# A change to a kernel

A Trainium2 kernel in Tile. Each change is traced through the code before it is run; then its result is given, and at the end why.

## The inputs

From the reference program:

~~~python
D_MODEL = 2048
BATCH = 1
SEQ = 256
DEPTH = 1
PLE_DIM = 256
R_HEADS = 16
R_HEAD = 64
R_WIDTH = R_HEADS * R_HEAD
DECAY_LORA = 64
AAA_LORA = 64
GATE_LORA = 160
R_GN_EPS = 64e-5
RWKV_COLS = 3 * R_WIDTH + DECAY_LORA + AAA_LORA + GATE_LORA
M_HEADS = 8
M_QK = 64
M_V = 128
M_WIDTH = M_HEADS * M_V
CONV_K = 4
CHUNK = 128
M_NORM_EPS = 1e-6
MLSTM_COLS = 2 * M_HEADS * M_QK + 2 * M_WIDTH + 2 * M_HEADS
GATE_COLS = 2 * D_MODEL
IN_COLS = RWKV_COLS + MLSTM_COLS + GATE_COLS
N_GROUPS = 4
EXPERTS_PER_GROUP = 8
N_EXPERTS = N_GROUPS * EXPERTS_PER_GROUP
TOP_K = 2
D_EXPERT = 512
MOE_BLOCK = 128
LN_EPS = 1e-5
ALPHA = (2 * DEPTH) ** 0.25
BETA = (8 * DEPTH) ** -0.25
kernel_name = 'hybrid_rwkv7_mlstm_hmoe_block'
F32 = jnp.float32
~~~

The reference program's inputs, by name, type and shape:

~~~text
x: float32 [1, 256, 2048]
p: float32 [1, 1, 256, 256]
w_in: float32 [1, 2048, 10544]
mu_shift: float32 [1, 3360]
w0: float32 [1, 1024]
w_w2: float32 [1, 64, 1024]
a0: float32 [1, 1024]
w_a2: float32 [1, 64, 1024]
w_g2: float32 [1, 160, 1024]
k_k: float32 [1, 1024]
k_a: float32 [1, 1024]
r_k: float32 [1, 16, 64]
lnx_w: float32 [1, 1024]
lnx_b: float32 [1, 1024]
conv_w: float32 [1, 4, 1024]
conv_b: float32 [1, 1024]
i_bias: float32 [1, 8]
f_bias: float32 [1, 8]
mh_w: float32 [1, 1024]
b_gate: float32 [1, 4096]
w_br: float32 [1, 1024, 2048]
w_bm: float32 [1, 1024, 2048]
w_out: float32 [1, 2048, 2048]
ln1_w: float32 [1, 2048]
ln1_b: float32 [1, 2048]
w_rg: float32 [1, 2048, 4]
b_rg: float32 [1, 4]
w_re: float32 [1, 2048, 32]
b_re: float32 [1, 32]
w_gate: float32 [1, 32, 2048, 512]
w_up: float32 [1, 32, 2048, 512]
w_down: float32 [1, 32, 512, 2048]
w_pg: float32 [1, 2048, 2048]
w_ple: float32 [1, 256, 2048]
ln2_w: float32 [1, 2048]
ln2_b: float32 [1, 2048]
~~~

## The kernel

This version passes the check below. Parts that the changes do not touch are left out, as marked.

~~~python
import math
from contextlib import ExitStack
import numpy as np
import concourse.bass as bass
import concourse.tile as tile
from concourse import mybir
from concourse._compat import with_exitstack
FT = mybir.dt.float32
FR = mybir.dt.float32r
I32 = mybir.dt.int32
AF = mybir.ActivationFunctionType
OP = mybir.AluOpType
AX = mybir.AxisListType
ENG = mybir.EngineType
D = 2048
T = 256
NE = 32
ALPHA = 2.0 ** 0.25
CDEC = math.exp(-0.5)
_VEC = {}
_n = 0
for _name, _w in (("mu_r", 8), ("mu_k", 8), ("mu_v", 8), ("mu_l", 3), ("w0", 8), ("a0", 8), ("k_k", 8),
# ... lines 23 to 26 left out
NVEC = _n
_CST = {}
# ... lines 29 to 34 left out
NCST = _n
# ... lines 36 to 39 left out
    def put(name, a):
        c[:, _CST[name]:_CST[name] + a.shape[1]] = a
# ... lines 42 to 59 left out
def _selectors():
    s = np.zeros((8, 8, 128), np.float32)
    for h in range(8):
        s[h, h, :] = 1.0
    return s.reshape(8, 1024)
PG_AT = (-1, 1, 4, 8, 10, 12, 14, 16, 18, 20)
NPG = 206
AHEAD = 4
PLE_K = (6, 8, 8, 8)
LN2_POOL = (1, 3, 5, 7)
HOOK_GU, HOOK_LN, HOOK_IT = (-10, -5, 1, 7), 12, 17
Y_M1, Y_TG = (0, 1), (0, 1)
Y_PRO = (1, 1, 1, 2, 1, 1, 2, 2, 1, 1, 1, 1, 1, 2, 1, 2)
def _carve(t, off, *dims, p0=0, p1=128):
    n = int(np.prod(dims))
    ap = t[p0:p1, off:off + n]
    if len(dims) > 1:
        names = "abcde"[:len(dims)]
        ap = ap.rearrange("p (%s) -> p %s" % (" ".join(names), " ".join(names)),
                          **{m: d for m, d in zip(names, dims)})
    return ap
@with_exitstack
def hybrid_block(ctx: ExitStack, tc: tile.TileContext, xt, xp, vec, cst, sel8, rows, ln1c, pt, w_lora, w_rkv, w_qk,
# ... lines 83 to 85 left out
    pe, act, dve, pool, sp = nc.tensor, nc.scalar, nc.vector, nc.gpsimd, nc.sync
    mm = pe.matmul
    sb = ctx.enter_context(tc.tile_pool(name="sb", bufs=1))
    ps = ctx.enter_context(tc.tile_pool(name="ps", bufs=1, space=bass.MemoryType.PSUM))
    ctx.enter_context(tc.manual_schedule())
    def dump(name, ap):
        if dbg is not None and name in dbg:
            sp.dma_start(dbg[name], ap)
    def bank2():
        return ps.tile([128, 2, 512], FT, name="dps", tag="d", bufs=2)
    def bank():
        return ps.tile([128, 512], FT, name="mps", tag="m", bufs=4)
    def big(i, dt=FT):
        return sb.tile([128, 4096], dt, name=f"B{i}", tag=f"B{i}")
    B = [big(i, FR if i in (2, 7, 8, 9) else FT) for i in range(12)]
    M = sb.tile([128, 1024], FT, name="M")
    C = sb.tile([128, NCST], FT, name="C")
    V = sb.tile([128, NVEC], FT, name="V")
    V1 = sb.tile([128, 35], FT, name="V1")
    sm = sb.tile([128, 160], FT, name="sm")
    def passing(dt=FT):
        return sb.tile([128, 1280], dt, name="R", tag="R")
    R0 = passing()
    def cst_(name, w=None, o=0):
        return C[:, _CST[name] + o:_CST[name] + o + (w or 128)]
    def v_(name, i):
        return V[:, _VEC[name] + i:_VEC[name] + i + 1]
    ident = cst_("ident")
# ... lines 114 to 136 left out
    def unit(kind, srcs, nk, ncol, mv, evac):
        u = len(units)
        units.append((kind, nk, ncol, mv, evac))
        for k in range(0, nk, 2):
            loads.append([s[:, k:k + 2, :] for s in srcs])
            subs.extend([(u, k, len(loads) - 1), (u, k + 1, len(loads) - 1)])
    def issue(n):
        while state["dma"] < min(n, len(loads)):
            i = state["dma"]
            o = 0
            for s in loads[i]:
                w = s.shape[-1]
                sp.dma_start(wraw[i % 4][:, :, o:o + w], s)
                o += w
            state["dma"] += 1
            if i in between:
                between[i]()
    def split(n):
        while state["split"] < min(n, len(subs)):
            i = state["split"]
            u, k, d = subs[i]
            ncol = units[u][2]
            src, h = wraw[d % 4][:, k % 2, :ncol], wh[i % 4][:, :ncol]
            act.activation(h, src, AF.Copy)
            dve.tensor_tensor(wl[i % 4][:, :ncol], src, h.bitcast(FT), op=OP.subtract)
            if k % 2 == 1:
                issue(d + 5)
            state["split"] += 1
    mixers, evacs = [], []
    clock = {"wait": 0}
    def empty(n=1, every=False):
        while n and evacs:
            try:
                next(evacs[0])
                n -= 1
            except StopIteration:
                evacs.pop(0)
        assert n or not evacs or not every
# ... lines 175 to 190 left out
    def drain():
        empty(100, True)
        while mixers:
            try:
                next(mixers[0])
            except StopIteration:
                mixers.pop(0)
# ... lines 198 to 245 left out
    Q = _carve(F1, 1548, 2, 256)
    Kp = _carve(F1, 2060, 2, 256)
    PR = _carve(K1, 0, 2, 2, 2, 128)
# ... lines 249 to 252 left out
    QK = _carve(K1, 3072, 2, 256)
# ... lines 254 to 257 left out
    BA = _carve(K2, 0, 2, 4, 4, 128)
    TG = _carve(K0, 0, 2, 4, 2, 64)
# ... lines 260 to 268 left out
    def shift_mix(dst, src, mu, omu):
        act.activation(dst, src, AF.Identity, bias=0.0, scale=omu)
        dve.scalar_tensor_tensor(dst[:, 1:], src[:, :255], mu, dst[:, 1:], op0=OP.mult, op1=OP.add)
    def chunk_of(p_, c):
        return p_[:, c // 2, (c % 2) * 256:(c % 2) * 256 + 256]
    def vm(name, i):
        return v_(name, i), V1[:, _VEC[name] + i:_VEC[name] + i + 1]
    def evac_lora(p_):
        mu, omu = vm("mu_l", 0)
        shift_mix(zl, chunk_of(p_, 0), mu, omu)
        mu, omu = vm("mu_l", 1)
        shift_mix(zg0, chunk_of(p_, 1), mu, omu)
        mu, omu = vm("mu_l", 2)
        shift_mix(zg1, chunk_of(p_, 2)[:32], mu[:32], omu[:32])
        act.activation(igfg, chunk_of(p_, 2), AF.Copy)
        yield
        act.activation(zl[:64], zl[:64], AF.Tanh)
        act.activation(zg0, zg0, AF.Sigmoid)
        act.activation(zg1, zg1, AF.Sigmoid)
    def evac_rk(g):
        def f(p_):
            while free["zr"] < g - 1:
                yield
            for c in range(2):
                shift_mix(zr[:, c], chunk_of(p_, c), *vm("mu_r", 2 * g + c))
                yield
                shift_mix(zk[:, c], chunk_of(p_, 2 + c), *vm("mu_k", 2 * g + c))
                yield
            if g:
                mixers.append(rwkv(g))
        return f
    def evac_v(g):
        def f(p_):
            while free["zv"] < g - 1:
                yield
            for c in range(4):
                shift_mix(zv[:, c // 2, c % 2], chunk_of(p_, c), *vm("mu_v", 2 * g + c))
                yield
            if g == 0:
                mixers.append(rwkv(0))
        return f
    def pairs(out_, lhsT, rhs):
        for i in range(2):
            r = slice(64 * i, 64 * i + 64)
            mm(out_[r], lhsT[r], rhs[r], start=True, stop=True)
# ... lines 314 to 319 left out
        pw, pa, pg = bank(), bank(), bank()
# ... lines 321 to 346 left out
        dve.tensor_tensor(cs, cs, mid.to_broadcast([128, 4, 129]), op=OP.subtract)
# ... lines 348 to 385 left out
        for tb in range(2):
# ... lines 387 to 400 left out
        for tb in range(2):
# ... lines 402 to 456 left out
        for tb in range(2):
# ... lines 458 to 465 left out
        for tb in range(2):
# ... lines 467 to 522 left out
        py = bank()
# ... lines 524 to 535 left out
        dve.tensor_tensor(lo_, yT, hi.bitcast(FT), op=OP.subtract)
        free["y"] = g
        yield 1
    def norm(ys, tb):
        n = len(ys)
        for q, y in enumerate(ys):
            m = mean[:, tb, q::n]
            dve.tensor_reduce(m, y, axis=AX.X, op=OP.add)
            dve.tensor_scalar(m, m, -1.0 / 64, None, op0=OP.mult)
            dve.tensor_tensor(yN[:, tb, q::n], y, m[:, :, None].to_broadcast([128, 4 // n, 64]), op=OP.add)
        act.activation(ysq[:, tb], yN[:, tb], AF.Square)
        dve.tensor_reduce(rstd[:, tb], ysq[:, tb], axis=AX.X, op=OP.add)
        act.activation(rstd[:, tb], rstd[:, tb], AF.Sqrt, scale=1.0 / 64, bias=eps_r)
        dve.reciprocal(rstd[:, tb], rstd[:, tb])
        dve.tensor_tensor(yN[:, tb], yN[:, tb], rstd[:, tb, :, None].to_broadcast([128, 4, 64]), op=OP.mult)
# ... lines 551 to 568 left out
    sel = _carve(K1, 768, 8, 128, p1=8)
# ... lines 570 to 578 left out
        def f(p_):
            while free["zr"] < 3:
                yield
            for c in range(4):
                src, d, i = chunk_of(p_, c), dst[:, c], 4 * w + c
                act.activation(d, src, AF.Identity, scale=v_("cw3", i), bias=v_("conv_b", i))
                for j in range(1, 4):
                    dve.scalar_tensor_tensor(d[:, j:], src[:, :256 - j], v_("cw%d" % (3 - j), i), d[:, j:],
                                             op0=OP.mult, op1=OP.add)
                yield
            act.activation(sgq, dst, AF.Sigmoid)
            dve.scalar_tensor_tensor(dst, dst, 1.0 if w == 0 else 0.125, sgq, op0=OP.mult, op1=OP.mult)
        return f
    def evac_mv(w):
        def f(p_):
            while free["Q"] < 3:
                yield
            for tb in range(2):
                act.activation(vm_[:, tb, 4 * w:4 * w + 4, :128], p_[:, tb].rearrange("p (h n) -> p h n", h=4),
                               AF.Copy)
                yield
            if w == 0:
                pool.memset(vm_[:, :, :, 128:129], 1.0)
            else:
                mixers.append(mlstm())
        return f
    def evac_o(w):
        def f(p_):
            for b in range(2):
                act.activation(so[:, 4 * w + 2 * b:4 * w + 2 * b + 2].rearrange("p c t -> p (c t)"), p_[:, b],
                               AF.Sigmoid)
                yield
            free["o"] = w
        return f
    def mlstm():
# ... lines 614 to 619 left out
        for tb in range(2):
            pe.transpose(pc[:, tb * 128:tb * 128 + 128], igfg[:, tb * 128:tb * 128 + 128], ident)
        for tb in range(2):
# ... lines 623 to 644 left out
        for tb in range(2):
# ... lines 646 to 650 left out
        for tb in range(2):
# ... lines 652 to 657 left out
        held = {}
        def scores(h):
            c, n = h // 2, slice(64 * (h % 2), 64 * (h % 2) + 64)
            e = ew[h % 2]
            p0 = bank()
            held[h] = [p0]
            mm(p0[:, 256:], sel[:, h, :], Mrow, start=True, stop=True)
            mm(p0[:, :256], kT[n, c, :128], qT[n, c, :], start=True, stop=True)
            dve.tensor_scalar(e[:, :256], p0[:, 256:], gcol[:, 0, h:h + 1], 0.0, op0=OP.add, op1=OP.min)
            dve.tensor_scalar(e[:, 256:], p0[:, 384:], gcol[:, 1, h:h + 1], 0.0, op0=OP.add, op1=OP.min)
            act.activation(e, e, AF.Exp)
        def scores_late(h):
            c, n = h // 2, slice(64 * (h % 2), 64 * (h % 2) + 64)
            held[h].append(bank())
            mm(held[h][1][:, :128], kT[n, c, 128:], qT[n, c, 128:], start=True, stop=True)
        def finish(h):
            e = ew[h % 2]
            p0, p1 = held[h]
            ed = e.rearrange("p (a b) -> p a b", b=128)
            dve.tensor_tensor(ed[:, ::2, :], ed[:, ::2, :], cst_("tri")[:, None, :].to_broadcast([128, 2, 128]),
                              op=OP.mult)
            dve.tensor_tensor(e[:, :256], e[:, :256], p0[:, :256], op=OP.mult)
            dve.tensor_tensor(e[:, 256:], e[:, 256:], p1[:, :128], op=OP.mult)
        def values(h):
            e = ew[h % 2]
            pn = held[h][1][:, 128:386]
            mm(pn[:, :129], e[:, :128], vm_[:, 0, h, :], start=True, stop=True)
            mm(pn[:, 129:], e[:, 128:256], vm_[:, 0, h, :], start=True, stop=False)
            mm(pn[:, 129:], e[:, 256:], vm_[:, 1, h, :], start=False, stop=True)
            pn2 = pn.rearrange("p (s n) -> p s n", s=2)
            dve.scalar_tensor_tensor(den[:, :, None], pn2[:, :, 128:129], -1.0, mcol[:, :, h:h + 1], op0=OP.mult,
                                     op1=OP.max)
            dve.tensor_tensor(den[:, :, None], den[:, :, None], pn2[:, :, 128:129], op=OP.max)
            dve.reciprocal(den, den)
        def copy_out(h):
            pn2 = held.pop(h)[1][:, 128:386].rearrange("p (s n) -> p s n", s=2)
            for tb in range(2):
                act.activation(hN[:, tb, h, :], pn2[:, tb, :128], AF.Copy, scale=den[:, tb:tb + 1])
        def spread(h):
            for tb in range(2):
                dve.bn_stats(hst, hN[:, tb, h, :])
                dve.bn_aggr(hmv[:, tb, h], hst)
# ... lines 700 to 722 left out
        for h2 in range(5):
# ... lines 724 to 733 left out
            for j in range(2):
                for tb in range(2):
                    pe.transpose(py[:, j * 256 + tb * 128:j * 256 + tb * 128 + 128], hN[:, tb, 2 * h2 + j, :],
                                 ident)
            for j in range(2):
                h = 2 * h2 + j
                dve.scalar_tensor_tensor(yTm[:, j], py[:, j * 256:j * 256 + 256], v_("mh_w", h), so[:, h],
                                         op0=OP.mult, op1=OP.mult)
            hi, lo_ = ymh[:, 2 * h2:2 * h2 + 2], yml[:, 2 * h2:2 * h2 + 2]
            act.activation(hi, yTm, AF.Copy)
            dve.tensor_tensor(lo_, yTm, hi.bitcast(FT), op=OP.subtract)
            yield 1
    def evac_gate(u):
        def f(p_):
            for c in range(4):
                i = 4 * u + c
                act.activation(gates[i // 16][:, i % 16], chunk_of(p_, c), AF.Sigmoid, bias=v_("b_gate", i))
                yield
        return f
    fl = lambda a: a.rearrange("p c t -> p (c t)")
    ym, mix, xa = [], [], []
    def evac_br(u):
        def f(p_):
            for b in range(2):
                gt = fl(gates[0][:, 4 * u + 2 * b:4 * u + 2 * b + 2])
                dve.tensor_tensor(gt, gt, p_[:, b], op=OP.mult)
                yield
        return f
    def evac_bm(u):
        def f(p_):
            if u == 0:
                mix.extend(_carve(big(i, FR), 0, 16, 256) for i in (4, 5))
            for b in range(2):
                i = 4 * u + 2 * b
# ... lines 768 to 772 left out
                hi = fl(mix[0][:, i:i + 2])
                act.activation(hi, gr, AF.Copy)
                dve.tensor_tensor(fl(mix[1][:, i:i + 2]), gr, hi.bitcast(FT), op=OP.subtract)
                yield
        return f
    stats = _carve(sm, 16, 2, 4, 6)
    def evac_out(u):
        def f(p_):
            x1, xres = xa
            for tb in range(2):
                o = slice(512 * u, 512 * u + 512)
                dve.scalar_tensor_tensor(x1[:, tb, o], xres[:, tb, o], ALPHA, p_[:, tb], op0=OP.mult,
                                         op1=OP.add)
                dve.bn_stats(stats[:, tb, u], x1[:, tb, o])
                yield
        return f
    wg_ = [None] * 12
    def place(i):
        if wg_[i] is None:
            wg_[i] = big(i)
        return wg_[i]
    def expert(e):
        return 8 * (e % 4) + e // 4
    QS = (2, 1, 0, 3)
    gus = [(e, q) for e in range(NE) for q in QS]
    gu_free = [0, 1, 2, 3]
    gu_at, gu_place = {}, {}
    def load_gu(n=8):
        while n and gu_free and len(gu_at) < len(gus):
            n -= 1
            e, q = gus[len(gu_at)]
            gu_place[e, q] = gu_free.pop(0)
            w = gu_at[e, q] = place(gu_place[e, q])
            for j, src in enumerate((w_gate, w_up)):
                s = src[expert(e)].rearrange("(p k) f -> p (k f)", k=16)
                sp.dma_start(w[:, j * 2048:j * 2048 + 2048], s[:, q * 2048:q * 2048 + 2048])
    ring = []
    for e in range(NE):
        ring += [("pg", PG_AT.index(e - 1), 0)] if e - 1 in PG_AT else []
        ring += [("dn", e, 0), ("dn", e, 1)]
    loaded = [0]
    def item(*key):
        return place((10, 5, 6, 7)[ring.index(key) % 4])
    def load_items(n):
        for kind, e, q in ring[loaded[0]:loaded[0] + n]:
            w = item(kind, e, q)
            if kind == "dn":
                s = w_down[expert(e)].rearrange("(c p) n -> p c n", p=128)
                w = w.rearrange("p (c n) -> p c n", c=2)
                for c in range(2) if e == NE - 1 else (slice(0, 2),):
                    sp.dma_start(w[:, c], s[:, 2 * q:2 * q + 2][:, c])
            else:
                sp.dma_start(w[:, :18 * NPG], w_pg[e])
        loaded[0] += n
    lnr = _carve(B[11], 0, 2, 2048)
    lnc = _carve(sm, 128, 2, 16)
    def load_lnr():
        sp.dma_start(sm[:, 128:160], ln1c)
        for i in range(2):
            sp.dma_start(lnr[:, i], rows[i:i + 1, :].to_broadcast([128, 2048]))
    xm = (xh, xl)
    def u_rk(g):
        unit("T", [w_rkv[0, g], w_rkv[1, g]], 16, 512, xm, evac_rk(g))
    def u_v(g):
        unit("T", [w_rkv[2, g], w_rkv[2, g + 1]], 16, 512, xm, evac_v(g))
    def u_gt(*us):
        for u in us:
            unit("T", [w_gt[u]], 16, 512, xm, evac_gate(u))
# ... lines 841 to 855 left out
    for w in range(2):
        unit("T", [w_o[w]], 16, 512, xm, evac_o(w))
    n_in = len(units)
    for u in range(4):
        unit("T", [w_br[u]], 8, 512, (yrh, yrl), evac_br(u))
    n_br = len(units)
    for u in range(4):
        unit("T", [w_bm[u]], 8, 512, ym, evac_bm(u))
    n_bm = len(units)
    n_ld = len(loads)
    for u in range(4):
        unit("N", [w_out[u]], 16, 512, mix, evac_out(u))
# ... lines 868 to 871 left out
    for q in range(4):
        sp.dma_start(xraw[:, 4 * q:4 * q + 4], xt[:, 4 * q:4 * q + 4])
        if q < 3:
            issue(q + 1)
        if q == 0:
            sp.dma_start(V, vec)
    sp.dma_start(C, cst)
    pool.dma_start(lwt, lw[0])
    pool.dma_start(lg1t, lg1[0])
    pool.dma_start(ifbt.rearrange("p w h -> p (w h)"), ifb.to_broadcast([128, 16]))
    def vec_ready():
        pool.memset(Gf.rearrange("p a b c -> p (a b c)"), 0.0)
        dve.tensor_scalar(V1[:, :27], V[:, :27], -1.0, 1.0, op0=OP.mult, op1=OP.add)
        dve.tensor_scalar(V1[:, 27:], V[:, _VEC["k_a"]:_VEC["k_a"] + 8], -1.0, 1.0, op0=OP.mult, op1=OP.add)
    def part_x(q):
        s = slice(4 * q, 4 * q + 4)
        act.activation(xh[:, s], xraw[:, s], AF.Copy)
        dve.tensor_tensor(xl[:, s], xraw[:, s], xh[:, s].bitcast(FT), op=OP.subtract)
    part_x(0)
    at_step.update({1: lambda: part_x(1), 4: lambda: part_x(2), 8: lambda: part_x(3), 10: vec_ready})
    pool.memset(resets, 1.0)
    pool.memset(resets[:, :, 0:1], 0.0)
    pool.memset(BA.rearrange("p a b c d -> p (a b c d)"), 0.0)
    run(n_in)
    run(n_br)
    drain()
    rw = passing()
    wrt = _carve(rw, 0, 16, 36)
    brt = _carve(rw, 576, 36)
    ptT = _carve(M, 256, 2, 256)
    sp.dma_start(wrt, w_rt)
    sp.dma_start(ptT, pt)
    sp.dma_start(brt, b_rt.to_broadcast([128, 36]))
    run(n_bm)
    x1 = _carve(big(8), 0, 2, 2048)
    acc = _carve(big(9), 0, 2, 2048)
    xa.extend((x1, acc))
    for tb in range(2):
        sp.dma_start(acc[:, tb], xp[tb * 128:tb * 128 + 128, :])
    run(len(units))
    empty(100, True)
    load_items(3)
    mv = sm[:, 8:12].rearrange("p (s w) -> p s w", s=2)
    nmu = sm[:, 15:16]
    for tb in range(2):
# ... lines 917 to 919 left out
        if tb == 0:
            dve.scalar_tensor_tensor(nmu, mv[:, 0, 0:1], -1.0, mv[:, 0, 1:2], op0=OP.mult, op1=OP.mult)
    x1T = _carve(big(4), 0, 16, 256)
    plt = bank()
    for q in range(4):
        o = slice(512 * q, 512 * q + 512)
        act.activation(x1[:, 0, o], x1[:, 0, o], AF.Identity, scale=mv[:, 0, 1:2], bias=nmu)
        dve.tensor_scalar(x1[:, 1, o], x1[:, 1, o], mv[:, 1, 0:1], mv[:, 1, 1:2], op0=OP.subtract, op1=OP.mult)
    def logits(k):
        j = k % 4
        for i in range(2):
            mm(plt[32 * j:32 * j + 32, 256 * i:256 * i + 256], wrt[:, k, 4 * i:4 * i + 32], x1T[:, k, :],
               start=k < 4 and i == 0, stop=k >= 12 and i == 1)
    for q in range(4):
        for half in range(2):
            pt_ = bank()
            for j in range(2):
                k = 4 * q + 2 * half + j
                for tb in range(2):
                    pe.transpose(pt_[:, j * 256 + tb * 128:j * 256 + tb * 128 + 128],
                                 x1[:, tb, k * 128:k * 128 + 128], ident)
            for j in range(2):
                k = 4 * q + 2 * half + j
# ... lines 943 to 948 left out
        for tb in range(2):
# ... lines 950 to 960 left out
    for tb in range(2):
# ... lines 962 to 964 left out
    for tb in range(2):
        act.activation(acc[:, tb].rearrange("t (p k) -> t k p", k=16),
                       x1[:, tb].rearrange("t (k p) -> t k p", k=16), AF.Copy, scale=ALPHA)
    def ple(u, pp=None):
        n = min(NPG, D - NPG * u)
        o = slice(NPG * u, NPG * u + n)
        w, wp = (_carve(item("pg", u, 0), *a) for a in ((0, 16, NPG), (16 * NPG, 2, NPG)))
        halves = lambda b: b.rearrange("p (s n) -> p s n", s=2)[:, :, :n]
        pd = bank2() if u else None
        pp = halves(pd[:, 0] if u else pp)
        k0 = 0
        for k1 in PLE_K * (u == 0) + (16,):
            for k in range(k0, k1):
                for tb in range(2):
                    mm(pp[:, tb], x1T[:, k, tb * 128:tb * 128 + 128], w[:, k, :n], start=k == 0 and tb == 0,
                       stop=k == 15 and tb == 1)
            k0 = k1
            if k1 < 16:
                yield
        pq = halves(pd[:, 1] if u else bank())
        for tb in range(2):
            for k in range(2):
                mm(pq[:, tb], ptT[:, k, tb * 128:tb * 128 + 128], wp[:, k, :n], start=k == 0 and tb == 0,
                   stop=k == 1 and tb == 1)
        load_items(1)
        sg = _carve(passing(), 0, 2, NPG)[:, :, :n]
        act.activation(sg, pp, AF.Sigmoid)
        dve.tensor_tensor(sg, sg, pq, op=OP.mult)
        dve.tensor_tensor(acc[:, :, o], acc[:, :, o], sg, op=OP.add)
# ... lines 994 to 998 left out
    def rt(*dims):
        n = int(np.prod(dims))
        a = _carve(M, ro[0], *dims)
        ro[0] += n
        return a
# ... lines 1004 to 1006 left out
    def first_max(src, n, top, sel_):
        tmp = rt(2, n)
        t1 = rt(2, 1)
        dve.tensor_reduce(top, src, axis=AX.X, op=OP.max)
        dve.tensor_tensor(tmp, src, top.to_broadcast([128, 2, n]), op=OP.is_equal)
        dve.tensor_tensor(tmp, tmp, cst_("io32", n)[:, None, :].to_broadcast([128, 2, n]), op=OP.mult)
        dve.tensor_reduce(t1, tmp, axis=AX.X, op=OP.min)
        dve.tensor_tensor(sel_, tmp, t1.to_broadcast([128, 2, n]), op=OP.is_equal)
# ... lines 1015 to 1028 left out
    wts, rnk = (sb.tile([128, 2, 4, 8], FT, name=n) for n in ("wts", "rnk"))
# ... lines 1030 to 1046 left out
    cnt = sb.tile([1, 32], I32, name="cnt")
# ... lines 1048 to 1050 left out
    def expert_weights():
        dve.tensor_reduce(gw, eg, axis=AX.X, op=OP.add)
        dve.reciprocal(gw, gw)
        dve.tensor_scalar(w1, ee, 1.0, None, op0=OP.add)
        dve.reciprocal(w1, w1)
        dve.tensor_tensor(w1, w1, gw, op=OP.mult)
        dve.tensor_tensor(w2, w1, ee, op=OP.mult)
        dve.tensor_tensor(s1, s1, w1.to_broadcast([128, 2, 8]), op=OP.mult)
        dve.tensor_tensor(s2, s2, w2.to_broadcast([128, 2, 8]), op=OP.mult)
        dve.tensor_tensor(wt12, s1, s2, op=OP.add)
        dve.tensor_tensor(wts, tall(wt12), wide(gsel), op=OP.mult)
    xg = _carve(B[11], 0, 16, 128)
    yq = _carve(B[11], 2048, 2048)
    OH = _carve(M, 0, 2, 128)
    hb = _carve(M, 768, 128)
# ... lines 1066 to 1068 left out
    xgo = [_carve(C, _CST[n], 16, 32) for n in ("eye64", "tris")]
    hbo = [_carve(sm, 32, 128), _carve(V, 0, 128)]
    def gather(oh, dst, n):
        for k0 in range(0, 16, 4):
            pf = bank().rearrange("p (k s) -> p k s", k=4)[:, :, :n]
            for k in range(4):
                kc = k0 + k
                for tb in range(2):
                    mm(pf[:, k, :], x1[:, tb, kc * 128:kc * 128 + 128], oh[:, tb, :], start=tb == 0, stop=tb == 1)
            act.activation(dst[:, k0:k0 + 4, :], pf, AF.Copy)
    def hot_quad(e0):
        dve.tensor_tensor(OH.rearrange("p s (e n) -> p s e n", e=4),
                          rnk[:, :, :, e0 // 4, None].to_broadcast([128, 2, 4, 32]),
                          cst_("io32", 32)[:, None, None, :].to_broadcast([128, 2, 4, 32]), op=OP.is_equal)
    def gather_quad(e0, lo=0):
        gather(OH[:, :, lo:], xg[:, :, lo:], 128 - lo)
        dve.tensor_tensor(OH.rearrange("p s (e n) -> p s e n", e=4), OH.rearrange("p s (e n) -> p s e n", e=4),
                          wts[:, :, :, e0 // 4, None].to_broadcast([128, 2, 4, 32]), op=OP.mult)
    def up_part(e, q, xs, pu):
        w = _carve(gu_at[e, q], 0, 2, 4, 512)
        for k in range(4):
            for j in range(4):
                mm(pu[32 * j:32 * j + 32].rearrange("p (a f) -> p a f", a=2), xs[:, 4 * q + k, :],
                   w[:, :, k, 128 * j:128 * j + 128], start=q == QS[0] and k == 0,
                   stop=q == QS[-1] and k == 3)
    def glu(pu, dst):
        act.activation(dst, pu[:, :128], AF.Sigmoid)
        dve.tensor_tensor(dst, dst, pu[:, :128], op=OP.mult)
        dve.tensor_tensor(dst, dst, pu[:, 128:256], op=OP.mult)
    def turn_h(h):
        ph = bank()
        pe.transpose(ph[:, :128], h, ident)
        act.activation(h, ph[:, :128], AF.Copy)
        return h
    def down(e, hT_, pd=None, cs=range(4)):
        pd = bank() if pd is None else pd
        for c in cs:
            w = _carve(item("dn", e, c // 2), 0, 2, 2048)
            for j in range(4):
                mm(pd[32 * j:32 * j + 32, :], hT_[:, 32 * c:32 * c + 32], w[:, c % 2, 512 * j:512 * j + 512],
                   start=c == 0, stop=c == 3)
        return pd
    def weights(sw, swt):
        pw = bank()
        for tb in range(2):
            pe.transpose(pw[:, tb * 128:tb * 128 + 128], sw[:, tb, :], ident)
        act.activation(swt, pw[:, :256], AF.Copy)
        return pw
    def scatter():
        SWT = _carve(passing(), 0, 256)
        weights(OH, SWT)
        yield
        for j in range(4):
            pt_, o = bank2(), slice(512 * j, 512 * j + 512)
            for tb in range(2):
                mm(pt_[:, tb, :], SWT[:, tb * 128:tb * 128 + 128], yq[:, o], start=True, stop=True)
            dve.tensor_tensor(acc[:, :, o], acc[:, :, o], pt_, op=OP.add)
    def hot(dst, e, base, n, ranks=None):
        ranks = rnk[:, :, e % 4, e // 4] if ranks is None else ranks
        dve.tensor_scalar(rsh, ranks, float(-base), None, op0=OP.add)
        for tb in range(2):
            dve.tensor_scalar(dst[:, tb, :].rearrange("p (j n) -> p j n", j=n),
                              cst_("io32", 32)[:, None, :].to_broadcast([128, n, 32]), rsh[:, tb:tb + 1], None,
                              op0=OP.is_equal)
    def pick(oh, src=None, yo=None):
        src = x1 if src is None else src
        yo = _carve(passing(), 0, 512) if yo is None else yo
        pz = bank()
        for tb in range(2):
            for j in range(4):
                mm(pz[32 * j:32 * j + 32, :], oh[:, tb, :], src[:, tb, 512 * j:512 * j + 512], start=tb == 0,
                   stop=tb == 1)
        act.activation(yo, pz, AF.Copy)
        return yo
    def turn(yo, dst):
        pz = bank()
        for i in range(4):
            pe.transpose(pz[:, 128 * i:128 * i + 128], yo[:, 128 * i:128 * i + 128], ident)
        act.activation(dst.rearrange("p (j i) s -> p i j s", i=4),
                       pz.rearrange("p (i j s) -> p i j s", i=4, s=32), AF.Copy)
    def gather_over(e, base, dst):
        hot(OHo, e, base, 1)
        turn(pick(OHo), dst)
    def weights_over(e, base, r):
        oh = _carve(r, 512, 2, 128)
        hot(oh, e, base, 4)
        oh = oh.bitcast(FT)
        pw = weights(oh, _carve(r, 1024, 256))
        for tb in range(2):
            mm(pw[:, 256:257], oh[:, tb, :], wts[:, tb, e % 4, e // 4:e // 4 + 1], start=tb == 0, stop=tb == 1)
        dve.tensor_copy(wsl, pw[:, 256:257])
    def scatter_over(pd, r, zs):
        yh, yl, oht = _carve(r, 0, 512), _carve(r, 512, 512), _carve(r, 1024, 256)
        act.activation(yh, pd, AF.Copy, scale=wsl)
        dve.scalar_tensor_tensor(yl, pd, wsl, yh.bitcast(FT), op0=OP.mult, op1=OP.subtract)
        for tb in range(2):
            pz = [bank() if z is None else z for z in zs[4 * tb:4 * tb + 4]]
            for y in (yh, yl):
                for j, z in enumerate(pz):
                    q = slice(32 * j, 32 * j + 32)
                    mm(z, oht[q, tb * 128:tb * 128 + 128], y[q], start=y is yh, stop=y is yl)
            for j, z in enumerate(pz):
                o = slice(512 * j, 512 * j + 512)
                dve.tensor_tensor(acc[:, tb, o], acc[:, tb, o], z, op=OP.add)
    def block_over(e, base, h):
        r = passing(FR)
        pd = down(e, turn_h(h))
        weights_over(e, base, r)
        scatter_over(pd, r, [None] * 8)
    def rest(e, c0, base):
        if base < T:
            with tc.If(c0 > base):
                gather_over(e, base, xgo[0])
                pu = bank()
                for q in QS:
                    up_part(e, q, xgo[0], pu[:, :256])
                glu(pu, hbo[0])
                block_over(e, base, hbo[0])
                rest(e, c0, base + 32)
    def count(e):
        return nc.values_load(cnt[0:1, expert(e):expert(e) + 1], min_val=0, max_val=256,
                              skip_runtime_bounds_check_because="a count of 256 tokens")
    lr = _carve(yq, 0, 512)
    lsel = _carve(yq, 512, 4, 128)
    lsel4 = _carve(yq, 1024, 128)
    same = _carve(yq, 1152, 128)
    full, wrow, idx = V1[:, 1:3], V1[:, 3:4], V1[:, 4:5].bitcast(I32)
    mvj, dj, sj, mrow, rrow, stj = V1[:, 5:7], V1[:, 7:8], V1[:, 8:9], V1[:, 9:10], V1[:, 10:11], V1[:, 11:17]
    def last_ready():
        for i in range(2):
            n = slice(32 * i, 32 * i + 4)
            sp.dma_start(lr[n], rows[2 + i:3 + i, :].rearrange("o (j n) -> (o j) n", j=4))
            dve.tensor_copy(lsel[n], ident[n, n, None].to_broadcast([4, 4, 128]))
            dve.tensor_copy(lsel4[n].rearrange("p (j n) -> p j n", j=4), ident[n, n, None].to_broadcast([4, 4, 32]))
        dve.tensor_copy(same.rearrange("p (j n) -> p j n", j=4),
                        cst_("eye32", 32)[:, None, :].to_broadcast([128, 4, 32]))
        own = rnk[:, :, (NE - 1) % 4, (NE - 1) // 4]
        dve.tensor_scalar(full, cst_("tok", 2), cnt_l, None, op0=OP.add)
        dve.scalar_tensor_tensor(full, own, -2.0, full, op0=OP.mult, op1=OP.add)
        dve.scalar_tensor_tensor(full, own, 0.0, full, op0=OP.is_ge, op1=OP.mult)
        dve.tensor_tensor(full, full, own, op=OP.add)
    def spread_rows(ln2, lj):
        for i in range(2):
            n = slice(32 * i, 32 * i + 4)
            for j in range(4):
                pz = bank()
                mm(pz, lsel[n, j, :], lr[n], start=True, stop=True)
                act.activation(ln2[:, i, 512 * j:512 * j + 512], pz, AF.Copy)
            pz = bank()
            mm(pz, lsel4[n], lr[n], start=True, stop=True)
            act.activation(lj[:, i], pz, AF.Copy)
    def norm_all(ln2, ob):
        for tb in range(2):
            for u in range(4):
                dve.bn_stats(stats[:, tb, u], acc[:, tb, 512 * u:512 * u + 512])
            dve.bn_aggr(mv[:, tb], stats[:, tb])
            act.activation(mv[:, tb, 1:2], mv[:, tb, 1:2], AF.Sqrt, bias=eps_l)
            dve.reciprocal(mv[:, tb, 1:2], mv[:, tb, 1:2])
            for u in range(4):
                o = slice(512 * u, 512 * u + 512)
                a, z = acc[:, tb, o], ob[:, tb, o]
                dve.scalar_tensor_tensor(z, a, mv[:, tb, 0:1], ln2[:, 0, o], op0=OP.subtract, op1=OP.mult)
                if 4 * tb + u in LN2_POOL:
                    act.activation(z, z, AF.Copy, scale=mv[:, tb, 1:2])
                    pool.tensor_tensor(z, z, ln2[:, 1, o], op=OP.add)
                else:
                    dve.scalar_tensor_tensor(z, z, mv[:, tb, 1:2], ln2[:, 1, o], op0=OP.mult, op1=OP.add)
            sp.dma_start(out[tb * 128:tb * 128 + 128, :], ob[:, tb])
    def rows_ready(base, w):
        oh = _carve(w, 1536, 2, 128)
        hot(oh, NE - 1, base, 4, full)
        pick(oh[:, :, :32], acc, _carve(w, 1024, 512))
        pw = bank()
        for tb in range(2):
            mm(pw[:, :1], oh[:, tb, :], wts[:, tb, (NE - 1) % 4, (NE - 1) // 4, None], start=tb == 0, stop=tb == 1)
        for tb in range(2):
            mm(pw[:, 1:2], oh[:, tb, :], cst_("row4", 1, tb), start=tb == 0, stop=tb == 1)
        dve.tensor_copy(wrow, pw[:, :1])
        dve.tensor_tensor(idx, pw[:, 1:2], cst_("tile", 1), op=OP.add)
    def rows_out(pd, w):
        lj, a, z = _carve(w, 0, 2, 512), _carve(w, 1024, 512), _carve(w, 1792, 512)
        dve.scalar_tensor_tensor(z, pd, wrow, a, op0=OP.mult, op1=OP.add)
        dve.bn_stats(stj, z)
        dve.bn_aggr(mvj, stj)
        pz = bank()
        mm(pz[:, :1], same, mvj[:, :1], start=True, stop=True)
        dve.scalar_tensor_tensor(dj, pz[:, :1], -0.25, mvj[:, :1], op0=OP.mult, op1=OP.add)
        dve.scalar_tensor_tensor(sj, dj, dj, mvj[:, 1:2], op0=OP.mult, op1=OP.add)
        mm(pz[:, 1:2], same, sj, start=True, stop=True)
        dve.tensor_scalar(mrow, pz[:, :1], 0.25, None, op0=OP.mult)
        act.activation(rrow, pz[:, 1:2], AF.Sqrt, scale=0.25, bias=eps_l)
        dve.scalar_tensor_tensor(z, z, mrow, lj[:, 0], op0=OP.subtract, op1=OP.mult)
        dve.reciprocal(rrow, rrow)
        dve.scalar_tensor_tensor(z, z, rrow, lj[:, 1], op0=OP.mult, op1=OP.add)
        pool.indirect_dma_start(out=out.rearrange("t (j n) -> (t j) n", j=4),
                                out_offset=bass.IndirectOffsetOnAxis(ap=idx, axis=0), in_=z, in_offset=None)
    hot_quad(0)
    yo = pick(OH[:, :, :32])
    c0 = count(0)
    next(ple0)
    turn(yo, xg[:, :, :32])
    next(ple0)
    expert_weights()
    with tc.If(c0 > 32):
        gather_over(0, 32, xgo[0])
        with tc.If(c0 > 64):
            gather_over(0, 64, xgo[1])
    for e in range(NE - 1):
        i = e % 4
        with tc.If(c0 > 96):
            rest(e, c0, 96)
            gather_over(e, 32, xgo[0])
            gather_over(e, 64, xgo[1])
        if e < NE - 2:
            hot(OHo, e + 1, 32, 1)
        if e:
            pu, pu2 = bank2(), bank2()
        pus = [pu[:, 0, :256], pu[:, 1, :256], pu2[:, 0, :256]]
        for q in QS:
            up_part(e, q, xg[:, :, 32 * i:32 * i + 32], pus[0])
            with tc.If(c0 > 32):
                up_part(e, q, xgo[0], pus[1])
                with tc.If(c0 > 64):
                    up_part(e, q, xgo[1], pus[2])
            gu_free.append(gu_place[e, q])
            load_gu()
        if e == NE - 2:
            load_items(2)
        glu(pus[0], hb)
        if e == 0:
            list(ple0)
            gather_quad(0, 32)
        with tc.If(c0 > 32):
            glu(pus[1], hbo[0])
            with tc.If(c0 > 64):
                glu(pus[2], hbo[1])
        c1 = count(e + 1)
        if e < NE - 2:
            with tc.If(c1 > 32):
                turn(pick(OHo), xgo[0])
                with tc.If(c1 > 64):
                    gather_over(e + 1, 64, xgo[1])
        pd = down(e, turn_h(hb))
        if e >= NE - 4:
            r = passing(FR)
            weights_over(e, 0, r)
            scatter_over(pd, r, [None] * 8)
        for j in range(4 if e < NE - 4 else 0):
            src, dst = pd[32 * j:32 * j + 32, :], yq[32 * i:32 * i + 32, 512 * j:512 * j + 512]
            act.activation(dst, src, AF.Copy)
        r = passing(FR)
        with tc.If(c0 > 32):
            turn_h(hbo[0])
            weights_over(e, 32, r)
            with tc.If(c0 > 64):
                down(e, turn_h(hbo[1]), pu[:, 0])
            down(e, hbo[0], pu2[:, 1])
        if e < NE - 3:
            load_items(2)
        with tc.If(c0 > 32):
            scatter_over(pu2[:, 1], r, [pu[:, 1], pu2[:, 0], None, None, None, None, pu2[:, 1], pu[:, 1]])
            with tc.If(c0 > 64):
                weights_over(e, 64, r)
                scatter_over(pu[:, 0], r, [None] * 8)
        c0 = c1
        if i == 3:
            sc = scatter()
            next(sc)
            hot_quad(e + 1)
            gather_quad(e + 1)
            list(sc)
        if e == NE - 4:
            last_ready()
        if e in PG_AT:
            list(ple(PG_AT.index(e)))
            if e == PG_AT[-1]:
                gu_free.append(4)
                load_gu()
    e = NE - 1
    ln2 = _carve(place(gu_free.pop()), 0, 2, 2048)
    wl_, ob = big((10, 5, 6, 7)[len(ring) % 4]), _carve(big((10, 5, 6, 7)[(len(ring) + 1) % 4]), 0, 2, 2048)
    spread_rows(ln2, _carve(wl_, 0, 2, 512))
    rows_ready(0, wl_)
    norm_all(ln2, ob)
    pu, pd = bank(), bank()
    for q in QS:
        up_part(e, q, xg[:, :, 96:], pu[:, :256])
    glu(pu, hb)
    act.activation(sm[:, 15:16], one_c, AF.Sqrt)
    down(e, turn_h(hb), pd)
    rows_out(pd, wl_)
    def rest_last(base):
        if base < T:
            with tc.If(c0 > base):
                gather_over(e, base, xgo[0])
                pu = bank()
                for q in QS:
                    up_part(e, q, xgo[0], pu[:, :256])
                glu(pu, hbo[0])
                rows_ready(base, wl_)
                rows_out(down(e, turn_h(hbo[0])), wl_)
                rest_last(base + 32)
    rest_last(32)
def _layout(i):
    f = lambda n: np.asarray(i[n])[0]
    A = np.ascontiguousarray
    perm = (16 * np.arange(128)[None, :] + np.arange(16)[:, None]).reshape(-1)
    kp = lambda w, n: A(w.reshape(n, 128, w.shape[1]).transpose(1, 0, 2))
    tiles = lambda w, c: A(np.stack([kp(w[:, o:o + c], w.shape[0] // 128) for o in range(0, w.shape[1], c)]))
    x, p, w_in = np.asarray(i["x"])[0], f("p"), f("w_in")
    a = {}
    a["xt"] = kp(x.T, 16)
    a["xp"] = A(x[:, perm])
    cols = {"mu_l": np.zeros(384, np.float32)}
    mu = f("mu_shift")
    cols["mu_r"], cols["mu_k"], cols["mu_v"] = mu[:1024], mu[1024:2048], mu[2048:3072]
    cols["mu_l"][:288] = mu[3072:]
    for n in ("w0", "a0", "k_k", "k_a", "lnx_w", "lnx_b", "conv_b", "mh_w", "b_gate"):
        cols[n] = f(n)
    cols["r_k"] = f("r_k").reshape(-1)
    for j in range(4):
        cols["cw%d" % j] = f("conv_w")[j]
    vec = np.zeros((128, NVEC), np.float32)
    for n, v in cols.items():
        vec[:, _VEC[n]:_VEC[n] + v.size // 128] = v.reshape(-1, 128).T
    a["vec"] = vec
    a["cst"] = _constants()
    a["sel8"] = _selectors()
    a["ln1c"] = A(np.concatenate([f("ln1_w").reshape(128, 16), f("ln1_b").reshape(128, 16)], 1))
    a["rows"] = A(np.stack([f("ln1_w")[perm], f("ln1_b")[perm], f("ln2_w"), f("ln2_b")]))
    a["pt"] = kp(p.T, 2)
    lora = np.zeros((D, 384), np.float32)
    lora[:, :288] = w_in[:, 3072:3360]
    lora[:, 288:296] = w_in[:, 5408:5416]
    lora[:, 320:328] = w_in[:, 5416:5424]
    a["w_lora"] = kp(lora, 16)
    a["w_rkv"] = A(tiles(w_in[:, :3072], 256).reshape(3, 4, 128, 16, 256))
    a["w_qk"] = tiles(w_in[:, 3360:4384], 512)
    a["w_mv"] = tiles(w_in[:, 4384:5408], 512)
    a["w_o"] = tiles(w_in[:, 5424:6448], 512)
    a["w_gt"] = tiles(w_in[:, 6448:], 512)
    low = np.concatenate([np.concatenate([f("w_w2"), f("w_a2")], 0).reshape(128, 4, 256),
                          f("w_g2")[:128].reshape(128, 4, 256)], 2)
    a["lw"] = A(low.transpose(1, 0, 2))
    a["lg1"] = A(f("w_g2")[128:].reshape(32, 4, 256).transpose(1, 0, 2))
    a["w_br"] = tiles(f("w_br"), 512)
    a["w_bm"] = tiles(f("w_bm"), 512)
    a["w_out"] = tiles(f("w_out")[:, perm], 512)
    a["ifb"] = A(np.concatenate([f("i_bias"), f("f_bias")])[None])
    a["w_rt"] = A(np.concatenate([f("w_rg"), f("w_re")], 1).reshape(128, 16, 36))
    a["b_rt"] = A(np.concatenate([f("b_rg"), f("b_re")])[None])
    for n in ("w_gate", "w_up", "w_down"):
        a[n] = A(f(n))
    n = -(-D // NPG)
    wpg, wpl = np.zeros((128, 16, n * NPG), np.float32), np.zeros((128, 2, n * NPG), np.float32)
    wpg[:, :, :D], wpl[:, :, :D] = f("w_pg").reshape(128, 16, D), kp(f("w_ple"), 2)
    cut = lambda w, m: w.reshape(128, m, n, NPG).transpose(2, 0, 1, 3).reshape(n, 128, m * NPG)
    a["w_pg"] = A(np.concatenate([cut(wpg, 16), cut(wpl, 2)], 2))
    return a
_INS = ["xt", "xp", "vec", "cst", "sel8", "rows", "ln1c", "pt", "w_lora", "w_rkv", "w_qk", "w_mv", "w_o", "w_gt", "lw",
        "lg1", "w_br", "w_bm", "w_out", "ifb", "w_rt", "b_rt", "w_gate", "w_up", "w_down", "w_pg"]
_OUTS = [((256, 2048), "float32")]
def kernel(**inputs):
# ... lines 1432 to 1435 left out
    from concourse.bass_utils import run_bass_kernel_spmd as _run
    nc = _bacc.Bacc("TRN2", target_bir_lowering=False, num_devices=1)
    laid = _layout(inputs)
    arrays, args = {}, []
    for name in _INS:
        a = laid[name]
        arrays[f"in_{name}_dram"] = a
        args.append(nc.dram_tensor(f"in_{name}_dram", a.shape, _mybir.dt.from_np(a.dtype), kind="ExternalInput").ap())
    for i, (shape, dtype) in enumerate(_OUTS):
        dt = _mybir.dt.from_np(_np.dtype(dtype))
        args.append(nc.dram_tensor(f"out_{i}_dram", shape, dt, kind="ExternalOutput").ap())
    with _tile.TileContext(nc) as tc:
        hybrid_block(tc, *args)
    r = _run(nc, [arrays], core_ids=[0])
    got = tuple(r.results[0][f"out_{i}_dram"] for i in range(len(_OUTS)))
    return got[0].reshape(1, 256, 2048)
~~~

## The check

Each version is built for the chip and then run in the instruction-level simulator with its race detector on. The run must end, and the outputs must be finite and agree with the reference within bounds. A version can fail by a data race, a semaphore race, a deadlock, NaN or inf, wrong values, a read of memory that it has not written, or a refusal by the build. The simulator fills memory that was never written with NaN and refuses most reads of bytes that still belong to an earlier tile. Tile gives a tile its slot at its first write; tiles of one tag take their slots in the order in which the code first writes them, while other ready work may be reordered; a deadlock over slots is found when the kernel is built. The race detector takes semaphore waits and drains, with what follows from them, as order. Queue order serves between TensorE's matmuls and transposes, except in the row-tile case below; on another engine it does not order a compute instruction's write after an earlier compute instruction's read, whatever the distance. It also counts as data races, when nothing orders them, two engines on one PSUM bank and 32-partition quadrant, reads included; two matmuls from different row tiles of one tiling mode into one bank and quadrant; and two Pool instructions in which different Q7 cores both read or both write the same 16 partitions, the cores being counted from each operand's start partition. A wait on an engine's compute instruction covers its earlier compute instructions. Most reads of SBUF or PSUM bytes last written under another tensor's name are refused, padding included.

## Change 1, to the kernel above

~~~diff
--- before.py
+++ after.py
@@ -810,8 +810,10 @@
     for e in range(NE):
         ring += [("pg", PG_AT.index(e - 1), 0)] if e - 1 in PG_AT else []
         ring += [("dn", e, 0), ("dn", e, 1)]
-    loaded = [0]
+    loaded, last_place = [0], []
     def item(*key):
+        if key == ("dn", NE - 1, 1):
+            return place(last_place[0])
         return place((10, 5, 6, 7)[ring.index(key) % 4])
     def load_items(n):
         for kind, e, q in ring[loaded[0]:loaded[0] + n]:
@@ -1189,17 +1191,15 @@
         return nc.values_load(cnt[0:1, expert(e):expert(e) + 1], min_val=0, max_val=256,
                               skip_runtime_bounds_check_because="a count of 256 tokens")
     lr = _carve(yq, 0, 512)
-    lsel = _carve(yq, 512, 4, 128)
-    lsel4 = _carve(yq, 1024, 128)
-    same = _carve(yq, 1152, 128)
+    lj = _carve(yq, 512, 2, 512)
+    same = _carve(yq, 1536, 128)
+    oh_l = _carve(yq, 1664, 2, 128)
     full, wrow, idx = V1[:, 1:3], V1[:, 3:4], V1[:, 4:5].bitcast(I32)
     mvj, dj, sj, mrow, rrow, stj = V1[:, 5:7], V1[:, 7:8], V1[:, 8:9], V1[:, 9:10], V1[:, 10:11], V1[:, 11:17]
     def last_ready():
-        for i in range(2):
-            n = slice(32 * i, 32 * i + 4)
-            sp.dma_start(lr[n], rows[2 + i:3 + i, :].rearrange("o (j n) -> (o j) n", j=4))
-            dve.tensor_copy(lsel[n], ident[n, n, None].to_broadcast([4, 4, 128]))
-            dve.tensor_copy(lsel4[n].rearrange("p (j n) -> p j n", j=4), ident[n, n, None].to_broadcast([4, 4, 32]))
+        pool.memset(lr, 0.0)
+        for j in range(4):
+            sp.dma_start(lr[32 * j:32 * j + 2], rows[2:4, 512 * j:512 * j + 512])
         dve.tensor_copy(same.rearrange("p (j n) -> p j n", j=4),
                         cst_("eye32", 32)[:, None, :].to_broadcast([128, 4, 32]))
         own = rnk[:, :, (NE - 1) % 4, (NE - 1) // 4]
@@ -1207,16 +1207,22 @@
         dve.scalar_tensor_tensor(full, own, -2.0, full, op0=OP.mult, op1=OP.add)
         dve.scalar_tensor_tensor(full, own, 0.0, full, op0=OP.is_ge, op1=OP.mult)
         dve.tensor_tensor(full, full, own, op=OP.add)
-    def spread_rows(ln2, lj):
-        for i in range(2):
-            n = slice(32 * i, 32 * i + 4)
-            for j in range(4):
+    def spread_rows(ln2):
+        r = passing(FR)
+        rh, rl, sel = _carve(r, 0, 512), _carve(r, 512, 512), _carve(r, 1024, 2, 128)
+        act.activation(rh, lr, AF.Copy)
+        dve.tensor_tensor(rl, lr, rh.bitcast(FT), op=OP.subtract)
+        dve.tensor_copy(sel, cst_("eye32", 2)[:, :, None].to_broadcast([128, 2, 128]))
+        yield
+        for j in range(4):
+            n = slice(32 * j, 32 * j + 2)
+            for i in range(2):
                 pz = bank()
-                mm(pz, lsel[n, j, :], lr[n], start=True, stop=True)
+                mm(pz, sel[n, i, :], rh[n], start=True, stop=False)
+                mm(pz, sel[n, i, :], rl[n], start=False, stop=True)
                 act.activation(ln2[:, i, 512 * j:512 * j + 512], pz, AF.Copy)
-            pz = bank()
-            mm(pz, lsel4[n], lr[n], start=True, stop=True)
-            act.activation(lj[:, i], pz, AF.Copy)
+                dve.tensor_copy(lj[32 * j:32 * j + 32, i], pz[32 * j:32 * j + 32])
+            yield
     def norm_all(ln2, ob):
         for tb in range(2):
             for u in range(4):
@@ -1234,20 +1240,19 @@
                 else:
                     dve.scalar_tensor_tensor(z, z, mv[:, tb, 1:2], ln2[:, 1, o], op0=OP.mult, op1=OP.add)
             sp.dma_start(out[tb * 128:tb * 128 + 128, :], ob[:, tb])
-    def rows_ready(base, w):
-        oh = _carve(w, 1536, 2, 128)
-        hot(oh, NE - 1, base, 4, full)
-        pick(oh[:, :, :32], acc, _carve(w, 1024, 512))
+    def rows_ready(base):
+        hot(oh_l, NE - 1, base, 4, full)
+        pick(oh_l[:, :, :32], acc, lr)
         pw = bank()
         for tb in range(2):
-            mm(pw[:, :1], oh[:, tb, :], wts[:, tb, (NE - 1) % 4, (NE - 1) // 4, None], start=tb == 0, stop=tb == 1)
-        for tb in range(2):
-            mm(pw[:, 1:2], oh[:, tb, :], cst_("row4", 1, tb), start=tb == 0, stop=tb == 1)
+            mm(pw[:, :1], oh_l[:, tb, :], wts[:, tb, (NE - 1) % 4, (NE - 1) // 4, None], start=tb == 0, stop=tb == 1)
+        for tb in range(2):
+            mm(pw[:, 1:2], oh_l[:, tb, :], cst_("row4", 1, tb), start=tb == 0, stop=tb == 1)
         dve.tensor_copy(wrow, pw[:, :1])
         dve.tensor_tensor(idx, pw[:, 1:2], cst_("tile", 1), op=OP.add)
-    def rows_out(pd, w):
-        lj, a, z = _carve(w, 0, 2, 512), _carve(w, 1024, 512), _carve(w, 1792, 512)
-        dve.scalar_tensor_tensor(z, pd, wrow, a, op0=OP.mult, op1=OP.add)
+    def rows_out(pd):
+        z = _carve(passing(), 0, 512)
+        dve.scalar_tensor_tensor(z, pd, wrow, lr, op0=OP.mult, op1=OP.add)
         dve.bn_stats(stj, z)
         dve.bn_aggr(mvj, stj)
         pz = bank()
@@ -1281,6 +1286,10 @@
             gather_over(e, 64, xgo[1])
         if e < NE - 2:
             hot(OHo, e + 1, 32, 1)
+        else:
+            ln2 = _carve(place((10, 5, 6, 7)[(len(ring) - 1) % 4]), 0, 2, 2048)
+            sr = spread_rows(ln2)
+            next(sr)
         if e:
             pu, pu2 = bank2(), bank2()
         pus = [pu[:, 0, :256], pu[:, 1, :256], pu2[:, 0, :256]]
@@ -1292,7 +1301,10 @@
                     up_part(e, q, xgo[1], pus[2])
             gu_free.append(gu_place[e, q])
             load_gu()
+            if e == NE - 2:
+                next(sr)
         if e == NE - 2:
+            last_place.append(gu_free.pop())
             load_items(2)
         glu(pus[0], hb)
         if e == 0:
@@ -1345,10 +1357,8 @@
                 gu_free.append(4)
                 load_gu()
     e = NE - 1
-    ln2 = _carve(place(gu_free.pop()), 0, 2, 2048)
-    wl_, ob = big((10, 5, 6, 7)[len(ring) % 4]), _carve(big((10, 5, 6, 7)[(len(ring) + 1) % 4]), 0, 2, 2048)
-    spread_rows(ln2, _carve(wl_, 0, 2, 512))
-    rows_ready(0, wl_)
+    ob = _carve(item("dn", NE - 2, 0), 0, 2, 2048)
+    rows_ready(0)
     norm_all(ln2, ob)
     pu, pd = bank(), bank()
     for q in QS:
@@ -1356,7 +1366,7 @@
     glu(pu, hb)
     act.activation(sm[:, 15:16], one_c, AF.Sqrt)
     down(e, turn_h(hb), pd)
-    rows_out(pd, wl_)
+    rows_out(pd)
     def rest_last(base):
         if base < T:
             with tc.If(c0 > base):
@@ -1365,8 +1375,8 @@
                 for q in QS:
                     up_part(e, q, xgo[0], pu[:, :256])
                 glu(pu, hbo[0])
-                rows_ready(base, wl_)
-                rows_out(down(e, turn_h(hbo[0])), wl_)
+                rows_ready(base)
+                rows_out(down(e, turn_h(hbo[0])))
                 rest_last(base + 32)
     rest_last(32)
 def _layout(i):
~~~

### Trace

1. The diff, hunk by hunk.
 - `item` sends `("dn", 31, 1)` to `place(last_place[0])` in place of the ring place.
 - `yq` is recarved: `lr` 0–512, `lj` 512–1536, `same` 1536–1664, `oh_l` 1664–1920. `lsel` and `lsel4` go.
 - `last_ready`: a Pool memset of `lr` and four DMAs of [2, 512].
 - `spread_rows` becomes a generator: tile of tag R (float32r), `rh`, `rl`, `sel`, banks of tag m, outputs `ln2` and `lj`.
 - `rows_ready` uses `oh_l` and `lr`. `rows_out` uses a tag-R tile for `z`, and `lr`, `lj`.
 - Trip e = 30 builds `ln2`, steps the generator, and pops a place.
 - Tail: `ob` is `item("dn", 30, 0)`; `wl_` goes.

2. Ring places. `PG_AT` has 10 entries, so the ring holds 64 + 10 = 74 items. The last ones are dn29 at 68, 69; dn30 at 70, 71; dn31 at 72, 73. Modulo 4 into (10, 5, 6, 7): dn29 has 10, 5; dn30 has 6, 7; dn31,0 has 10. `ln2` takes index 73 % 4 = 1, place 5, whose last contents are dn29,1. Its readers, `down(29, ...)` included those under `If`, are traced in trip 29, before `ln2` is written. The printed loads are 3 + 10 + 2·29 + 2 = 73. The passing kernel reads all 74 items, so one load lies in an omitted line, and after trip 28 indices 0–71 are in. Trip 29 loads none (`e < NE - 3` is false), and trip 30 loads 72 and 73. Does anything overwrite place 5 after `ln2`? Index 73 would have, and the new `item` diverts exactly that one.

3. Is `gu_free` non-empty at `last_place.append(gu_free.pop())`? There are five places (0–3, plus 4 after trip 20) and 128 quarters. Trip 30 begins with quarters 120–124 loaded. After its first q one is freed and 125 goes in; second, 126; third, 127; the fourth frees one with nothing left to load. So exactly one place remains, the one of quarter 123, and 124–127 keep the other four for e = 31. The pop precedes `load_items(2)`, hence `last_place[0]` exists when `item` asks. The tile is the same `wg_` object, so the DMA's write after `up_part`'s reads is a tracked dependency.

4. `lr`, by bytes. `yq` is last read as expert output by `scatter()` in trip 27 (i == 3), since trips 28 and up skip the copies to `yq`. `last_ready` runs in trip 28. `pool.memset(lr, 0.0)` writes all 128 partitions, then DMAs fill partitions 32j and 32j+1 from `rows[2:4, 512j:512j+512]`, shape [2, 512] on both sides. `act.activation(rh, lr, AF.Copy)` reads all partitions, every one written under B11. The DMAs overlap the memset, but that is a write-after-write within one tile and Tile inserts the wait.

5. Tag R has one slot. `r` spans 512 + 512 + 256 = 1280 columns, exactly the tile. Could its hold cross a later `passing()`? In trip 30 the `pick` calls under `c0 > 96` come before `next(sr)`; the pick under `e < NE - 2` is skipped; the next `passing(FR)` is after the q loop. The generator yields once after the setup and once per j, so calls are 1 + 4 and yields are 5: no `StopIteration`, and all reads of `r` are traced before that next tile. There is no cycle over the slot.

6. The selector. `same` shows `eye32` as p % 32 == n, so `sel[32j + i, i, :]` is 1 and the other row of the pair is 0. Matmul operands `sel[n, i, :]` [2, 128] and `rh[n]` [2, 512] share start partition 32j, both float32r; `scatter_over` already uses float32r row tiles at all four starts. The output is [128, 512] fp32, one bank. `rh` opens the group and `rl` closes it, so the sum restores `lr` to nearly fp32; 0 and 1 are exact. Is `eye32` intact after `xgo` took parts of C? `_constants` is left out, but the same columns serve `same` in trip 28, after `xgo` may have been written.

7. PSUM. Each (j, i) takes a fresh m bank, and both matmuls in it come from row tile 32j. A bank is reused by another row tile only after its evacuations, which waits order. Here is the suspicious pair: `act.activation(ln2..., pz, AF.Copy)` and `dve.tensor_copy(lj..., pz[32j:32j+32])` are reads of one bank by two engines with no data between them. The Trainium skill's PSUM page makes read against read a collision. Tile serializes any same-bank pair of two engines within a tensor, and `pz` is one tensor, so a wait stands between them.
 The q accumulation in `pus` uses d banks, so a `start=True` in an m bank clears none of its bits.

8. Values of `lj`. At partitions 32j to 32j+31, `lj[:, i]` gets row i, columns 512j onward. `pick` puts columns 512j of `acc` at the same partitions, so `rows_out` pairs them correctly. All four quadrants are written, so `lj[:, 0]` and `lj[:, 1]` are complete. Input and output of the DVE copy keep the same partitions.

9. `rows_ready(0)`: `hot` fills all of `oh_l` (two × four blocks of 32), then `pick(..., acc, lr)` overwrites `lr`. Its earlier readers, `rh` and `rl`, were in trip 30; the write waits for them. `rows_out` reads `lr` after that pick. In `rest_last` the order is `gather_over` (R tile), `rows_ready`, `down`, `rows_out` (R tile again). The earlier `z` is held until the indirect DMA has read it; that DMA depends on nothing later, so the slot comes free. `full` is not touched by `rows_ready`, so repeats are sound.

10. Tail tiles. `ob` is place 6, last read by `down(30)`, all traced earlier. Live at once: `ln2` in 5, `ob` in 6, dn31,0 in 10, dn31,1 in the popped place, quarters 124–127 in the other four: no overlap. `norm_all` finds `ln2` full: for j = 0..3 and i = 0, 1 all [128, 2, 2048] is written. No reference to `wl_`, `lsel` or `lsel4` remains in the printed code, and no tile is added, so space does not grow.

11. Weighing. Every new name is written before its first read, places and slots are disjoint, and shapes agree. The riskiest access is the ACT and DVE double read of `pz`, closed by Tile's same-bank serialization within the tensor; next is the diverted `dn` place, closed by `last_place.append(gu_free.pop())` preceding `load_items(2)`. What remains is the unseen load and builder rules for a two-row float32r matmul, on which the Trainium skill does not say more. The forecast is that the version passes.

Verdict before the run: it passes the check (chance of passing: 82 in 100).

### Result

The version passed the check.

## Why change 1 passed

A near version deadlocked:

~~~text
DeadlockException: Deadlock detected!
Tile R_47101 (needed by I-47096, BassTileConditionalBlock from kernel.py::1283) is waiting for a slot of tag 'R' (without tag= or offset=, a tile's tag is its name) of pool 'sb' (bufs=1); all of that tag's slots are held by R_47092.
If the tiles on a line above must be live at the same time, raise bufs= for their tag or give some of them another tag.
  line 1457, in kernel: with _tile.TileContext(nc) as tc:
~~~

From that version to this one:

~~~diff
--- before.py
+++ after.py
@@ -1287,4 +1287,8 @@
         if e < NE - 2:
             hot(OHo, e + 1, 32, 1)
+        else:
+            ln2 = _carve(place((10, 5, 6, 7)[(len(ring) - 1) % 4]), 0, 2, 2048)
+            sr = spread_rows(ln2)
+            next(sr)
         if e:
             pu, pu2 = bank2(), bank2()
@@ -1348,8 +1352,4 @@
         if e == NE - 4:
             last_ready()
-        if e == NE - 3:
-            ln2 = _carve(place((10, 5, 6, 7)[(len(ring) - 1) % 4]), 0, 2, 2048)
-            sr = spread_rows(ln2)
-            next(sr)
         if e in PG_AT:
             list(ple(PG_AT.index(e)))
~~~

The weak place is tag `R`, which has one slot. `spread_rows` takes it with `r = passing(FR)`, and `rh`, `rl` and `sel` are read by matmuls up to the last of four later steps, in trip 30's quarter loop.

In the near version the setup ran at the end of trip `NE - 3`. Trip 30 then opens with `with tc.If(c0 > 96):`, where `rest` and `gather_over` reach `passing()` through `pick`. That tile needs the slot, but the held tile's remaining reads are issued only after the block. The message names `R_47101`, needed by the conditional block at `kernel.py::1283`, with the slot held by `R_47092`. Counting back from the hunk, whose first line `if e < NE - 2:` is 1287, 1283 is that `If`. The holder is `spread_rows`' tile by the code: it is the only tile of tag `R` that is written before that block and read after it.

Here the setup sits in the `else` after the `If`. Between the first and the last `next(sr)` only `bank2`, `up_part` and `load_gu` are called; none of them calls `passing()`. The next request, `weights_over`'s `r`, follows all reads.

The deciding rule, one tile per slot until its last access, with slots taken in the order of first writes, comes from the message and the stated Tile behaviour; that the remaining reads keep their written place after the block comes from the kernel's `manual_schedule`.

The trace in hindsight. The forecast was right. Step 5 decided it: "the `pick` calls under `c0 > 96` come before `next(sr)`", with five steps against five yields; this is the order the near version broke. Step 11 ranked the bank read of `pz` above it, but the slot was the tighter place.

One step has false words. Step 10 says "no tile is added"; `spread_rows` and `rows_out` each add a `passing()` tile, on the existing tag R, so space still does not grow.

The ring places (68 to 73), 73 printed loads against 74 items, the freed place and the 1280 columns recount correctly. Steps 2 and 6 lean on left-out lines (the missing load, `eye32`). The pass settles step 11's doubt about the builder and the two-row float32r matmul; it settles nothing about the chip.

To carry over. When a tile of a one-slot tag is kept across generator steps in a kernel under `tc.manual_schedule()`, list every other request for that tag, those inside conditional blocks included, between its first write and its last read; moving the first write past such a block can decide whether the build finds a cycle.
